# A change to a kernel

A Trainium2 kernel in raw Bass. Each change is traced through the code before it is run; then its result is given, and at the end why.

## The inputs

From the reference program:

~~~python
D_MODEL = 1024
BATCH = 1
SEQ = 512
DEPTH = 2
GRID_W = 64
CTX_LEN = 256
EPS = 1e-6
F32 = jnp.float32
N_EVEN = (DEPTH + 1) // 2
N_ODD = DEPTH // 2
SSD_HEADS = 16
SSD_HEAD_DIM = 64
SSD_INNER = SSD_HEADS * SSD_HEAD_DIM
SSD_GROUPS = 2
SSD_R = SSD_HEADS // SSD_GROUPS
SSD_STATE = 128
SSD_BC = SSD_GROUPS * SSD_STATE
SSD_CHUNK = 128
DT_MIN = 1e-3
DT_MAX = 1e-1
MLSTM_HEADS = 4
MLSTM_QK_DIM = 128
MLSTM_V_DIM = 256
MLSTM_QK = MLSTM_HEADS * MLSTM_QK_DIM
MLSTM_INNER = MLSTM_HEADS * MLSTM_V_DIM
MLSTM_CHUNK = 128
CONV_K = 3
CONV_CH = SSD_INNER + 2 * SSD_BC + 2 * MLSTM_QK
CONV_SPLITS = (SSD_INNER, SSD_BC, SSD_BC, MLSTM_QK, MLSTM_QK)
EVEN_SPLITS = (CONV_CH, SSD_INNER, MLSTM_INNER, MLSTM_INNER, 2 * SSD_HEADS, 2 * MLSTM_HEADS, 2 * MLSTM_HEADS)
EVEN_PROJ = sum(EVEN_SPLITS)
EVEN_MIX = SSD_INNER + MLSTM_INNER
ATT_HEAD_DIM = 64
SWA_HEADS = 8
SWA_KV_HEADS = 2
DENSE_HEADS = 8
DENSE_KV_HEADS = 2
WINDOW = 128
BLOCK = 128
ROPE_THETA = 10000.0
N_GROUPS = 4
~~~

The reference program's inputs, by name, type and shape:

~~~text
x: float32 [1, 512, 1024]
c: float32 [1, 1024]
ctx: float32 [1, 256, 1024]
c_ctx: float32 [1024]
ada_w: float32 [2, 1024, 6144]
ada_b: float32 [2, 6144]
norm1_w: float32 [2, 1024]
norm2_w: float32 [2, 1024]
ev_w_in: float32 [1, 1024, 5680]
ev_conv_w: float32 [1, 3, 2560]
ev_conv_b: float32 [1, 2560]
ev_dt_bias: float32 [1, 2, 16]
ev_a_log: float32 [1, 2, 16]
ev_d_skip: float32 [1, 16]
ev_ssd_norm_w: float32 [1, 1024]
ev_ig_bias: float32 [1, 2, 4]
ev_fg_bias: float32 [1, 2, 4]
ev_mlstm_norm_w: float32 [1, 1024]
ev_w_out: float32 [1, 2048, 1024]
od_w_in: float32 [1, 1024, 1536]
od_sink: float32 [1, 8]
od_q_norm_w: float32 [1, 64]
od_k_norm_w: float32 [1, 64]
od_w_out: float32 [1, 1024, 1024]
moe_w_group: float32 [2, 1024, 4]
moe_w_expert: float32 [2, 1024, 16]
moe_w_gate: float32 [2, 4, 4, 1024, 256]
moe_w_up: float32 [2, 4, 4, 1024, 256]
moe_w_down: float32 [2, 4, 4, 256, 1024]
final_norm_w: float32 [1024]
~~~

## The kernel

This version passes the check below. Parts that the changes do not touch are left out, as marked.

~~~python
from contextlib import ExitStack
import numpy as np
import concourse.bass as bass
from concourse import mybir
from concourse.alu_op_type import AluOpType as ALU
F32 = mybir.dt.float32
BF16 = mybir.dt.bfloat16
I32 = mybir.dt.int32
ACT = mybir.ActivationFunctionType
AX = mybir.AxisListType
P = 128
D = 1024
# ... lines 13 to 16 left out
NT = TOK // P
CT = CTX // P
EPS = 1e-6
BANK = 512
# ... lines 21 to 50 left out
class Kit:
# ... lines 52 to 66 left out
        left = [(n, s) for n, s in zip(self.names, self.sems) if s not in done]
        self.names, self.sems = [n for n, _s in left], [s for _n, s in left]
        self.nc.clear_and_free_semaphores(done)
    def dram(self, name, shape, dt=F32):
        return self.nc.dram_tensor(name, shape, dt).ap()
    def keep(self, name, shape, dt=F32):
        return self.stack.enter_context(self.nc.sbuf_tensor(name, shape, dt))
def phase_front(kit):
    nc, A, consts, aT = kit.nc, kit.A, kit.consts, kit.aT
    with ExitStack() as st:
        sb = lambda n, s, d=F32: st.enter_context(nc.sbuf_tensor(f"fr_{n}", s, d))
        ps = lambda n, s: st.enter_context(nc.psum_tensor(f"fr_{n}", s, F32))
        crow, csil = sb("crow", [16, P]), sb("csil", [16, P])
        prow = sb("prow", [NCOL, P])
        bias, row = sb("bias", [P, BANK]), sb("row", [P, BANK])
        w = [kit.room[:, k * ADA_W:(k + 1) * ADA_W] for k in range(KD - 1)] + [kit.xzo[:, 0:2, :].rearrange("p t d -> p (t d)")]
        x, xn, junk = kit.yacc[:, 0:NT, :], kit.hacc[:, 0:NT, :], sb("junk", [P, D])
        ss, rs = sb("ss", [P, NT]), sb("rs", [P, NT])
        ps_c, ps_m, ps_p = ps("ps_c", [P, BANK]), ps("ps_m", [P, BANK]), ps("ps_p", [P, BANK])
        ps_x = [ps(f"ps_x{j}", [P, KD, P]) for j in range(2)]
        S = lambda n: kit.sem("fr_" + n)
        c_loaded, consts_loaded, bias_cleared, bias_loaded, rows_loaded, ccol_clear = (
            S(n) for n in ("c_loaded", "consts_loaded", "bias_cleared", "bias_loaded", "rows_loaded", "ccol_clear"))
        w_loaded, x_loaded = [S(f"w_loaded{k}") for k in range(KD)], [S(f"x_loaded{T}") for T in range(NT)]
        silu_done, c_turned, ccol_ready, mod_ready, row_ready, p_turned, pcol_ready, m_turned, mcol_ready, scaled = (
            S(n) for n in ("silu_done", "c_turned", "ccol_ready", "mod_ready", "row_ready", "p_turned", "pcol_ready", "m_turned", "mcol_ready", "scaled"))
# ... lines 93 to 99 stand in the diff
                v = A[name]
                src = v.rearrange("a (k p) -> (a k) p", p=P) if cond == 0 else v.rearrange("(k p) -> k p", p=P)
                sp.dma_start(crow[8 * cond:8 * cond + 8, :], src).then_inc(c_loaded, 16)
            sp.dma_start(consts[:, :], A["consts"]).then_inc(consts_loaded, 16)
            for T in range(NT):
                src = A["ctx"][0][T * P:(T + 1) * P, :] if T < CT else A["x"][0][(T - CT) * P:(T - CT + 1) * P, :]
                sp.dma_start(x[:, T, :], src).then_inc(x_loaded[T], 16)
            for k in range(KD):
                sp.dma_start(w[k][:, :], A["ada_w"][0][k * P:(k + 1) * P, 0:ADA_W]).then_inc(w_loaded[k], 16)
            kit.load_first(sp)
        @block.gpsimd
        def _(pool):
            nc.gpsimd.memset(bias[:, :], 0.0).then_inc(bias_cleared, 1)
            nc.gpsimd.memset(kit.ccol[:, :, :], 0.0).then_inc(ccol_clear, 1)
            kit.clear_first(nc)
        @block.scalar
        def _(act):
            act.wait_ge(bias_cleared, 1)
            for j in range(4):
                act.dma_start(bias[32 * j:32 * j + 2, :], A["ada_b"][0, j * BANK:(j + 1) * BANK].partition_broadcast(2)).then_inc(bias_loaded, 16)
            loads = [(prow[COL_W:COL_W + 3 * NCH, :], A["ev_conv_w"][0].rearrange("t (c p) -> (t c) p", p=P)),
                     (prow[COL_B:COL_B + NCH, :], A["ev_conv_b"][0].rearrange("(c p) -> c p", p=P)),
                     (prow[COL_N1:COL_N1 + 16, :], A["norm1_w"].rearrange("l (k p) -> (l k) p", p=P)),
                     (prow[COL_SSD:COL_SSD + 8, :], A["ev_ssd_norm_w"][0].rearrange("(k p) -> k p", p=P)),
                     (prow[COL_ML:COL_ML + 8, :], A["ev_mlstm_norm_w"][0].rearrange("(k p) -> k p", p=P))]
            for dst, src in loads:
# ... lines 126 to 254 left out
def begin_in_even(kit, scope):
    w_in = kit.A["ev_w_in"][0].rearrange("(k p) n -> p k n", p=P)
    kit.w_tail = scope.enter_context(kit.nc.sbuf_tensor("ie_w_tail", [P, KD, TAILW], F32))
    kit.w_conv = [scope.enter_context(kit.nc.sbuf_tensor(f"ie_w_conv{h}", [P, KD, 2 * P], F32)) for h in range(2)]
    kit.tail_clear, kit.tail_loaded = kit.sem("ie_tail_clear"), kit.sem("ie_tail_loaded")
    kit.w_loaded = [kit.sem(f"ie_w_loaded{h}") for h in range(2)]
# ... lines 261 to 268 left out
    kit.clear_first, kit.load_first = clear_first, load_first
def phase_in_even(kit):
# ... lines 271 to 285 left out
    with ExitStack() as st:
        sb = lambda n, s, d=F32: st.enter_context(nc.sbuf_tensor(f"ie_{n}", s, d))
# ... lines 288 to 303 left out
        pu = [st.enter_context(nc.psum_tensor(f"ie_pu{t}", [P, 2 * BANK], F32)) for t in range(2)]
        px = [st.enter_context(nc.psum_tensor(f"ie_px{t}", [P, NT // 3, 4, P], F32)) for t in range(2)]
# ... lines 306 to 316 left out
        S = lambda n: kit.sem("ie_" + n)
# ... lines 318 to 330 left out
        kit.z_stored = z_stored = [S(f"z_stored{s}") for s in range(4)]
# ... lines 332 to 351 left out
        def gates(dve, V, ch):
# ... lines 353 to 401 left out
            cr = slice(CTX - 1, None, -1)
            lr = slice(TOK - 1, CTX - 1, -1)
            ch(SCAN(g["mb"][:, cr], g["lf"][:, cr], g["i"][:, cr], 0.0, ALU.add, ALU.max))
            ch(SCAN(g["mb"][:, lr], g["lf"][:, lr], g["i"][:, lr], g["mb"][:, 0:1], ALU.add, ALU.max))
            pick(g["mm"][:, :], g["mf"][:, :], g["mb"][:, :], fwd8, bwd8)
            ch(V.memset(gc["min"][:, :], 0.0))
            ch(V.memset(gc["min2"][:, :], 0.0))
            ch(V.tensor_copy(gc["min"][:, 1:NT], g["mf"][:, P - 1:TOK - P:P]))
            ch(V.tensor_copy(gc["min2"][:, 0:1], g["mb"][:, P:P + 1]))
            ch(V.tensor_copy(gc["min2"][:, CT:NT - 1], g["mb"][:, CTX + P:TOK:P]))
            ch(V.tensor_copy(gc["min2"][:, NT - 1:NT], g["mb"][:, 0:1]))
            pick(gc["min"][:, :], gc["min"][:, :], gc["min2"][:, :], fwd8, bwd8)
            ch(TT(g["M"][:, :], g["mm"][:, :], g["b"][:, :], ALU.subtract))
            ch(TT(g["g"][:, :], g["i"][:, :], g["b"][:, :], ALU.subtract))
            pick(gc["end"][:, :], g["M"][:, P - 1:TOK:P], g["M"][:, 0:TOK:P], fwd8, bwd8)
            yield
            ch(TT(chunks(r["f"]), sc["tot"][:, :].unsqueeze(2).to_broadcast([NDT, NT, P]), chunks(r["ac"]), ALU.subtract))
            ch(TT(chunks(g["bf"]), gc["min"][:, :].unsqueeze(2).to_broadcast([NML, NT, P]), chunks(g["M"]), ALU.subtract))
            ch(TT(chunks(g["bb"]), chunks(g["g"]), gc["end"][:, :].unsqueeze(2).to_broadcast([NML, NT, P]), ALU.subtract))
            ch(TT(gc["end2"][:, :], gc["min"][:, :], gc["end"][:, :], ALU.subtract))
            dve.sem_inc(act_needs, 1)
            yield
            V.tensor_copy(packS[0:NDT, :], r["dt"][:, :])
            V.tensor_copy(packS[32:32 + NDT, :], r["ac"][:, :])
            V.tensor_copy(packM[0:NML, :], g["g"][:, :])
            dve.wait_ge(act_gave, 6)
# ... lines 428 to 434 stand in the diff
                     (gc["ib"][:, :], A["ev_ig_bias"].rearrange("a d h -> (a d h)")), (gc["fb"][:, :], A["ev_fg_bias"].rearrange("a d h -> (a d h)"))]
            for dst, src in small:
                sp.dma_start(dst, src.rearrange("(n o) -> n o", o=1)).then_inc(small_loaded, 16)
            for h in range(2):
                sp.dma_start(w_zvo[h][:, :, :], w_in[:, :, CONV_CH + h * BANK:CONV_CH + (h + 1) * BANK]).then_inc(z_loaded[h], 16)
            sp.wait_ge(zeros_ready, 1)
            for p in range(2, PAIRS):
                i, h = p // 2, p % 2
                sp.wait_ge(u_ready, 2 * p - 2)
                sp.dma_start(w_conv[h][:, :, :], w_in[:, :, p * HALF:(p + 1) * HALF]).then_inc(w_loaded[h], 16)
                for q in range(4):
                    sp.dma_start(y_rows[:, LEAST + (i - 1) * SHARE:LEAST + i * SHARE, 4 * h + q, :], zeros[:, :].unsqueeze(1).to_broadcast([P, SHARE, BANK // 4])).then_inc(y_cleared, 16)
            def load_ada(n):
                u, k = ADA_ORDER[n // KD] + 1, n % KD
                cols = u % (ADA_UNITS // DEPTH) * ADA_W
                sp.dma_start(ada_w[n % 3], A["ada_w"][u * DEPTH // ADA_UNITS][k * P:(k + 1) * P, cols:cols + ADA_W]).then_inc(ada_loaded[n % 3], 16)
            def load_z(b):
                sp.wait_ge(z_done, (b - 1) * NT)
                sp.dma_start(w_zvo[b % 2][:, :, :], w_in[:, :, CONV_CH + b * BANK:CONV_CH + (b + 1) * BANK]).then_inc(z_loaded[b % 2], 16)
            for h in range(2):
                sp.wait_ge(u_ready, NCH - 2 + 2 * h)
                load_ada(h)
            sp.wait_ge(feat_ready, NCH)
            load_ada(2)
            bias_view = A["ada_b"].rearrange("l n -> (l n)").rearrange("(u j x) -> j u x", j=4, x=BANK)
            for h in range(2):
# ... lines 461 to 480 left out
            for s in range(4):
                sp.wait_ge(z_stored[s], Z_V * 16)
# ... lines 483 to 576 left out
        def _(pool):
# ... lines 578 to 603 left out
            for m in range(GROUPS):
                b, T, s = m // NT, m % NT, m % 4
                pool.wait_ge(z_taken[s], m // 4 + 2)
                pool.dma_start(kit.zvo[T * P:(T + 1) * P, b * BANK:(b + 1) * BANK], stage[s][:, :]).then_inc(z_stored[s], 16)
                if 2 <= m < GROUPS - 2:
                    pool.wait_ge(z_stored[(m - 2) % 4], (m - 2) // 4 * 16 + 16)
# ... lines 610 to 733 left out
    after = kit.room5[:, 2 * (NT + 1) * D:RING * SLOT]
    kit.room, kit.beside = after[:, 0:20 * TOK], after[:, 20 * TOK:20 * TOK + 2 * BANK]
# ... lines 736 to 742 left out
    kit.rc_tiles = {n: [part(*shape) for _d in range(2)] for n, shape in (
        ("bcq", (12, P)), ("xb", (SSD_HEADS * SSD_P + SSD_GROUPS * SSD_STATE,)), ("kt", (ML_HEADS, ML_QK)), ("v1", (ML_HEADS, ML_V + 1)),
        ("mt", (SSD_HEADS, P)), ("pt", (ML_HEADS, P)), ("qw", (ML_HEADS, P)))}
    kit.rc_loaded = {n: [kit.sem(f"rc_{n}_loaded{d}") for d in range(2)] for n in kit.rc_tiles}
# ... lines 747 to 756 left out
def phase_recurrent(kit):
# ... lines 758 to 762 left out
    STEPS = [(d, i if d == 0 else turn - i) for a, b, turn in ((0, CT, CT - 1), (CT, NT, NT + CT - 1)) for i in range(a, b) for d in range(2)]
    NS = len(STEPS)
    KEEP = NS - 2
    visited = [T in [t for _d, t in STEPS[:n]] for n, (_, T) in enumerate(STEPS)]
    seconds = [n for n in range(NS) if visited[n]]
    LATE = seconds[-2:]
    with ExitStack() as st:
        sb = lambda n, s: st.enter_context(nc.sbuf_tensor(f"rc_{n}", s, F32))
        two = lambda n, s: [sb(f"{n}{d}", s) for d in range(2)]
        ps = lambda n, s: st.enter_context(nc.psum_tensor(f"rc_{n}", s, F32))
        bcq, xb, kt, v1, mt, pt, qw = (kit.rc_tiles[n] for n in ("bcq", "xb", "kt", "v1", "mt", "pt", "qw"))
        neg = sb("neg", [P, NT, NML])
        xdt, xde, kw = two("xdt", [P, SSD_HEADS, SSD_P]), two("xde", [P, SSD_HEADS, SSD_P]), two("kw", [P, ML_HEADS, ML_QK])
        yo, ho = two("yo", [P, HD]), two("ho", [P, MV])
        hst, hcd = two("hst", [P, SSD_HEADS, SSD_P]), two("hcd", [P, SSD_HEADS, SSD_P])
        cst = two("cst", [P, ML_HEADS, NV1])
        cdb, sdb = sb("cdb", [P, NDT, NT]), sb("sdb", [P, NML, NT])
        den, rec = two("den", [P, ML_HEADS]), two("rec", [P, ML_HEADS])
        ps_a, ps_n, ps_s = ps("ps_a", [P, HD]), ps("ps_n", [P, ML_HEADS, BANK]), ps("ps_s", [P, 2 * BANK])
        across = lambda a, n: ps_s[:, a:a + n * P].rearrange("p (g l) -> p g l", l=P)
        qk, cb, cbm = across(0, ML_HEADS), across(BANK, SSD_GROUPS), across(BANK + SSD_GROUPS * P, SSD_GROUPS)
        S = lambda n: kit.sem("rc_" + n)
        SS = lambda n: [S(f"{n}{d}") for d in range(2)]
        bcq_loaded, kt_loaded, pt_loaded, qw_loaded, mt_loaded, xb_loaded, v1_loaded = (
            kit.rc_loaded[n] for n in ("bcq", "kt", "pt", "qw", "mt", "xb", "v1"))
        decays_loaded, ones_ready, neg_ready = S("decays_loaded"), S("ones_ready"), S("neg_ready")
        scores_ready, yoff_ready, num_ready, ydiag_ready, hloc_ready, cloc_ready = (
            S(n) for n in ("scores_ready", "yoff_ready", "num_ready", "ydiag_ready", "hloc_ready", "cloc_ready"))
        relu_done, exp_ready, pexp_ready, ho_ready = (S(n) for n in ("relu_done", "exp_ready", "pexp_ready", "ho_ready"))
        xdt_ready, xde_ready, kw_ready, qw_ready, hcd_ready, y_added, h_added = (
            S(n) for n in ("xdt_ready", "xde_ready", "kw_ready", "qw_ready", "hcd_ready", "y_added", "h_added"))
        y_last, kit.wr_loaded = S("y_last"), S("wr_loaded")
        first_skip, first_gated, first_squared, first_mean, first_root = (
            S(n) for n in ("first_skip", "first_gated", "first_squared", "first_mean", "first_root"))
        kit.first_loaded = first_loaded = S("first_loaded")
        FIRST_Y, FIRST_H = kit.yacc[:, 0, :], kit.hacc[:, 0, :]
# ... lines 799 to 805 stand in the diff
            return ho[n % 2][:, :] if visited[n] else kit.hacc[:, STEPS[n][1], :]
        def added(n, late):
            return len([m for m in seconds if m <= n and (m not in LATE or late)])
        @block.sync
        def _(sp):
            def load(n):
                d, T = STEPS[n]
                rows = slice(T * P, (T + 1) * P)
                def ask(dst, src, loaded):
                    sp.dma_start(dst, src).then_inc(loaded[d], 16)
                sp.wait_ge(scores_ready, n - 1)
                if n >= 4:
                    sp.wait_ge(yoff_ready, n - 3)
                    sp.wait_ge(qw_ready, n - 3)
                ask(bcq[d][:, :, :], feat_v[:, :, rows], bcq_loaded)
                if n >= 4:
                    sp.wait_ge(num_ready, n - 1)
                ask(qw[d][:, :, :], kit.w_rows[4 * d:4 * d + 4, rows].partition_broadcast(P), qw_loaded)
                sp.wait_ge(num_ready, n - 1)
                ask(pt[d][:, :, :], kit.M_rows[4 * d:4 * d + 4, rows].partition_broadcast(P), pt_loaded)
                sp.wait_ge(ydiag_ready, n - 1)
                ask(mt[d][:, :, :], kit.ac_rows[16 * d:16 * d + 16, rows].partition_broadcast(P), mt_loaded)
                sp.wait_ge(hloc_ready, n - 1)
                ask(xb[d][:, :], kit.tokc[rows, 0:HD + 256], xb_loaded)
                if n < KEEP:
                    sp.wait_ge(kw_ready, n - 1)
                    ask(kt[d][:, :, :].rearrange("p h k -> p (h k)"), kit.tokc[rows, 2048:CONV_CH], kt_loaded)
# ... lines 833 to 836 left out
            for n in range(2, NS):
                load(n)
                if n == 4:
                    for s in range(4):
                        sp.wait_ge(kit.z_stored[s], 3 * NT * D // BANK // 4 * 16)
# ... lines 842 to 851 left out
        def _(pool):
# ... lines 853 to 855 left out
            last.then_inc(ones_ready, 1)
            def weigh_q(n):
                d, T = STEPS[n]
                pool.wait_ge(qw_loaded[d], n // 2 * 16)
                pool.wait_ge(bcq_loaded[d], n // 2 * 16 + 16)
                G.tensor_tensor(qw[d][:, :, :], qw[d][:, :, :], bcq[d][:, 4:8, :], ALU.mult).then_inc(qw_ready, 1)
            def weigh_x(n):
                d, T = STEPS[n]
                xs = xb[d][:, 0:HD].rearrange("p (h x) -> p h x", x=SSD_P)
                col = lambda c: kit.tokS[:, T, c + 16 * d:c + 16 * d + 16].unsqueeze(2).to_broadcast([P, SSD_HEADS, SSD_P])
                pool.wait_ge(xb_loaded[d], n // 2 * 16 + 16)
                if n >= 2:
                    pool.wait_ge(ydiag_ready, n - 1)
                G.tensor_tensor(xdt[d][:, :, :], xs, col(0), ALU.mult).then_inc(xdt_ready, 1)
                if n < KEEP:
                    if n >= 2:
                        pool.wait_ge(hloc_ready, n - 1)
                    G.tensor_tensor(xde[d][:, :, :], xs, col(96), ALU.mult).then_inc(xde_ready, 1)
            def weigh_k(n):
                d, T = STEPS[n]
                pool.wait_ge(kt_loaded[d], n // 2 * 16 + 16)
                if n >= 2:
                    pool.wait_ge(cloc_ready, n - 1)
                G.tensor_tensor(kw[d][:, :, :], kt[d][:, :, :], kit.tokM[:, T, 64 + 4 * d:68 + 4 * d].unsqueeze(2).to_broadcast([P, ML_HEADS, ML_QK]),
                                ALU.mult).then_inc(kw_ready, 1)
            def decay(n):
# ... lines 882 to 887 stand in the diff
            def add_up(n):
                d, T = STEPS[n]
                if n not in LATE:
                    pool.wait_ge(yo_ready, n + 1)
                    G.tensor_tensor(kit.yacc[:, T, :], kit.yacc[:, T, :], yo[d][:, :], ALU.add).then_inc(y_added, 1)
                pool.wait_ge(ho_ready, n + 1)
                G.tensor_tensor(kit.hacc[:, T, :], kit.hacc[:, T, :], ho[d][:, :], ALU.add).then_inc(h_added, 1)
            def add_skip():
                heads = kit.xs[:, :].rearrange("p (h x) -> p h x", x=SSD_P)
                pool.wait_ge(first_loaded, 64)
                G.tensor_tensor(heads, heads, kit.dsk[:, :].unsqueeze(2).to_broadcast([P, SSD_HEADS, SSD_P]), ALU.mult).then_inc(first_skip, 1)
                pool.wait_ge(first_skip, 1)
                pool.wait_ge(y_added, added(LAST_TO_0, False))
                G.tensor_tensor(FIRST_Y, FIRST_Y, kit.xs[:, :], ALU.add).then_inc(first_skip, 1)
            weigh_x(0)
            weigh_k(0)
            kit.retire("ie_", kit.z_stored)
            for n in range(NS):
                if 2 <= n < KEEP:
                    decay(n)
                if n + 1 < NS:
                    if n + 1 >= 2:
                        weigh_q(n + 1)
                    weigh_x(n + 1)
                    if n + 1 < KEEP:
                        weigh_k(n + 1)
                if n and visited[n - 1]:
                    add_up(n - 1)
                if n == 6:
                    add_skip()
            add_up(NS - 1)
        @block.scalar
        def _(act):
            ACTV = nc.scalar.activation
            ACTV(neg[:, :, :], kit.tokM[:, :, 0:NML], ACT.Copy, scale=-1.0).then_inc(neg_ready, 1)
            def decays_m(n):
                d, T = STEPS[n]
                act.wait_ge(pt_loaded[d], n // 2 * 16 + 16)
                if n == 0:
                    act.wait_ge(neg_ready, 1)
                for h in range(ML_HEADS):
                    last = ACTV(pt[d][:, h, :], pt[d][:, h, :], ACT.Relu, bias=neg[:, T, 4 * d + h:4 * d + h + 1])
                last.then_inc(relu_done, 1)
                act.wait_ge(relu_done, 2 * n + 1)
                ACTV(pt[d][:, :, :], pt[d][:, :, :], ACT.Exp, scale=-1.0).then_inc(pexp_ready, 1)
            def clamp_s(n):
                d, T = STEPS[n]
                act.wait_ge(mt_loaded[d], n // 2 * 16 + 16)
                for h in range(SSD_HEADS):
                    last = ACTV(mt[d][:, h, :], mt[d][:, h, :], ACT.Relu, scale=-1.0, bias=kit.tokS[:, T, 32 + 16 * d + h:33 + 16 * d + h])
                last.then_inc(relu_done, 1)
            def decays_s(n):
                d = n % 2
                act.wait_ge(relu_done, 2 * n + 2)
                ACTV(mt[d][:, :, :], mt[d][:, :, :], ACT.Exp, scale=-1.0).then_inc(exp_ready, 1)
            def give(n):
                d = n % 2
                act.wait_ge(rec_ready, n + 1)
                if visited[n] and n - 2 in seconds:
                    act.wait_ge(h_added, added(n - 2, True))
                for h in range(ML_HEADS):
# ... lines 949 to 959 left out
            for n in range(NS):
                if n + 1 < NS:
# ... lines 962 to 964 left out
                if n + 1 < NS:
                    decays_s(n + 1)
                if n == 7:
                    act.wait_ge(h_added, added(LAST_TO_0, True))
# ... lines 969 to 976 left out
        def _(pe):
# ... lines 978 to 989 left out
            def step(n):
# ... lines 991 to 1025 left out
                if n + 1 < NS:
# ... lines 1027 to 1040 left out
            for n in range(NS):
                step(n)
        @block.vector
        def _(dve):
# ... lines 1045 to 1061 left out
                dve.wait_ge(cbm_ready, 2 * n + 1)
                for g in range(SSD_GROUPS):
                    part = mt[d][:, g * QUARTER:(g + 1) * QUARTER, :]
                    TT(part, part, cbm[:, g:g + 1, :].to_broadcast([P, QUARTER, P]), ALU.mult).then_inc(mt_ready, 1)
            def take_yoff(n):
                d, T = STEPS[n]
                dve.wait_ge(yoff_ready, n - 1)
                if visited[n] and n - 2 in seconds:
                    dve.wait_ge(y_added, added(n - 2, n - 2 in LATE))
                TT(heads(y_place(n)), heads(ps_a[:, :]), kit.tokS[:, T, 64 + 16 * d:80 + 16 * d].unsqueeze(2).to_broadcast([P, SSD_HEADS, SSD_P]),
                   ALU.mult).then_inc(yoff_taken, 1)
            def invert(n):
                d, T = STEPS[n]
                dve.wait_ge(num_ready, n + 1)
                TT(den[d][:, :], ps_n[:, :, ML_V], kit.tokM[:, T, 96 + 4 * d:100 + 4 * d], ALU.max).then_inc(den_ready, 1)
                dve.wait_ge(den_ready, 2 * n + 1)
                STT(den[d][:, :], ps_n[:, :, ML_V], -1.0, den[d][:, :], ALU.mult, ALU.max).then_inc(den_ready, 1)
                dve.wait_ge(den_ready, 2 * n + 2)
                V.reciprocal(rec[d][:, :], den[d][:, :]).then_inc(rec_ready, 1)
            def take_ydiag(n):
                dve.wait_ge(ydiag_ready, n + 1)
                if n < 2:
                    V.tensor_copy(y_place(n), ps_a[:, :]).then_inc(yo_ready, 1)
                else:
                    dve.wait_ge(yoff_taken, n - 1)
                    TT(y_place(n), y_place(n), ps_a[:, :], ALU.add).then_inc(yo_ready, 1)
# ... lines 1088 to 1093 stand in the diff
                    dve.wait_ge(hcd_ready, n - 1)
                    TT(hst[d][:, :, :], hcd[d][:, :, :], heads(ps_a[:, :]), ALU.add).then_inc(h_ready, 1)
            def keep_c(n):
                d, T = STEPS[n]
                dve.wait_ge(cloc_ready, n + 1)
                if n < 2:
                    last = V.tensor_copy(cst[d][:, :, :], ps_n[:, :, 0:NV1])
                else:
                    if n == 2:
                        dve.wait_ge(decays_loaded, 32)
                    for h in range(ML_HEADS):
                        last = STT(cst[d][:, h, :], cst[d][:, h, :], sdb[:, 4 * d + h, T:T + 1], ps_n[:, h, 0:NV1], ALU.mult, ALU.add)
                last.then_inc(c_ready, 1)
            mask_scores(0)
            mask_m(0)
            for n in range(NS):
                d, T = STEPS[n]
                if n >= 2:
                    take_yoff(n)
                mask_s(n)
                invert(n)
                if n == NS - 1:
                    dve.wait_ge(first_root, 1)
                    for row, groups, at in ((FIRST_Y, SSD_GROUPS, 0), (FIRST_H, ML_HEADS, SSD_GROUPS)):
                        w = HD // groups
                        for g in range(groups):
                            V.tensor_scalar(row[:, g * w:(g + 1) * w], row[:, g * w:(g + 1) * w], kit.ors[:, at + g:at + g + 1], None, ALU.mult)
                take_ydiag(n)
                if n + 1 < NS:
# ... lines 1123 to 1142 left out
def phase_out(kit, layer, sources, w_out, K, h_out):
# ... lines 1144 to 1153 left out
    with ExitStack() as st:
        sb = lambda n, s, d=F32: st.enter_context(nc.sbuf_tensor(f"po{layer}_{n}", s, d))
        ps = lambda n, s: st.enter_context(nc.psum_tensor(f"po{layer}_{n}", s, F32))
# ... lines 1157 to 1165 left out
        ss, rs = sb("ss", [P, 8]), sb("rs", [P, 8])
        s2, r2 = sb("s2", [P, 2]), sb("r2", [P, count])
        wr, wr_loaded = kit.wr, kit.wr_loaded
        NV = 1 + 2 * len(sources)
        NSRC = len(sources)
        vec = kit.tokS[0:NV * KD, 0, :] if even else sb("vec", [NV * KD, P])
        small = kit.tokM[:, :, :].rearrange("p t c -> p (t c)") if even else sb("small", [P, 5 * P])
        piece = lambda a, *shape: small[:, a:a + int(np.prod(shape))].rearrange("p (a b) -> p a b", b=shape[1])
        vcol, part, shift = piece(0, NV, KD), piece(40, NSRC, 20), piece(80, NSRC, 20)
        prod, wrs = piece(120, KD, 20), [piece(280 + 160 * s, KD, 20) for s in range(NSRC)]
        if even:
            xs, zo, dsk = kit.xs, kit.zo, kit.dsk
        ps_t = ps("ps_t", [P, 2 * KD, P])
        ps_y = ps("ps_y", [P, D])
        ps_r = ps("ps_r", [P, BANK])
        S = lambda n: kit.sem(f"po{layer}_" + n)
        w_loaded, w_act, w_dve = [S(f"w_loaded{q}") for q in range(K // PIECE)], S("w_act"), S("w_dve")
        gate_loaded, mod_loaded, s2_ready = ([S(f"{n}{s}") for s in range(len(sources))] for n in ("gate_loaded", "mod_loaded", "s2_ready"))
        in_loaded, in_free, h_loaded = S("in_loaded"), S("in_free"), [S(f"h_loaded{j}") for j in range(2)]
        skip_ready, yg_ready, squared, ss_ready, rs_half, rs_ready, mix_ready = (
            S(n) for n in ("skip_ready", "yg_ready", "squared", "ss_ready", "rs_half", "rs_ready", "mix_ready"))
        turned, yT_act, yT_dve, y_ready, gated, h_ready, sq_ready, r2_half, r2_ready, tm_ready, t_ready = (
            S(n) for n in ("turned", "yT_act", "yT_dve", "y_ready", "gated", "h_ready", "sq_ready", "r2_half", "r2_ready", "tm_ready", "t_ready"))
        h_stored, t_stored = ([S(f"{n}{j}") for j in range(2)] for n in ("h_stored", "t_stored"))
        kit.t_stored = t_stored
        t_turned, tT_ready, logits_done, logits_out = S("t_turned"), S("tT_ready"), S("logits_done"), S("logits_out")
# ... lines 1192 to 1198 stand in the diff
            else:
                eng.wait_ge(in_loaded, (n - 1) * 48)
        yrow = lambda n: kit.yacc[:, tiles[n][3], :]
        hrow = lambda n: kit.hacc[:, tiles[n][3], :]
        @block.sync
        def _(sp):
            if even:
                w_view = w_out.rearrange("(k p) n -> p k n", p=P)
            def load_in(n):
                T = tiles[n][3]
                rows_T = slice(T * P, (T + 1) * P)
                if even:
                    sp.wait_ge(in_free, n)
                    sp.dma_start(xs[:, :], kit.tokc[rows_T, 0:D]).then_inc(in_loaded, 16)
                    sp.dma_start(zo[:, 0, :], kit.zvo[rows_T, 0:D]).then_inc(in_loaded, 16)
                    sp.dma_start(zo[:, 1, :], kit.zvo[rows_T, 2 * D:3 * D]).then_inc(in_loaded, 16)
            def load_h(n):
                src, t, s, T = tiles[n]
                if n >= 2:
                    sp.wait_ge(h_stored[n % 2], n // 2 * 16)
                    sp.wait_ge(tm_ready, n - 1)
                    sp.wait_ge(t_turned, n - 1)
                sp.dma_start(h[n % 2][:, :], src[t * P:(t + 1) * P, :]).then_inc(h_loaded[n % 2], 16)
            def early_rows(n):
                sp.wait_ge(t_stored[n % 2], n // 2 * 16 + 16)
                load_early(kit, sp, layer, n)
# ... lines 1225 to 1564 left out
        self.before = {q: order[i - RING] if i >= RING else None for i, q in enumerate(order)}
# ... lines 1566 to 1601 left out
def route_stage(kit, layer, tile0, N, st, ps_one, ps_two):
# ... lines 1603 to 1605 left out
    sb = lambda n, s, d=F32: st.enter_context(nc.sbuf_tensor(f"rt{layer}_{n}", s, d))
# ... lines 1607 to 1626 left out
    S = lambda n: kit.sem(f"rt{layer}_" + n)
    exp_asked, exp_given, chosen, counted, spread, placed, given, listed = (
        S(n) for n in ("exp_asked", "exp_given", "chosen", "counted", "spread", "placed", "given", "listed"))
# ... lines 1630 to 1632 left out
        S(n) for n in ("ids0_ready", "hot0_ready", "first_listed", "first_ready", "planned", "weighed"))
    kit.planned, kit.weighed = planned, weighed
# ... lines 1635 to 1798 left out
    kit.wgu = [kit.slot[s][:, 0:GU].rearrange("p (c k f) -> p c k f", c=2, k=KD) for s in range(RING)]
    kit.wd = [kit.slot[s][:, GU:GU + FF // P * D].rearrange("p (k d) -> p k d", d=D) for s in range(RING)]
    kit.wgu_loaded, kit.wd_loaded = ([kit.sem(f"ex{layer}_{n}{j}") for j in range(RING)] for n in ("wgu_loaded", "wd_loaded"))
    kit.w_views = [A[n][layer].rearrange("g e (p k) f -> (g e) p k f", p=P) for n in ("moe_w_gate", "moe_w_up", "moe_w_down")]
# ... lines 1803 to 1809 left out
    kit.load_c, kit.load_gu, kit.load_d = load_c, load_gu, load_d
# ... lines 1811 to 1816 left out
def begin_experts(kit, layer, scope):
    nc = kit.nc
    kit.xg = [scope.enter_context(nc.sbuf_tensor(f"ex{layer}_xg{j}", [P, D], F32)) for j in range(2)]
    kit.x_loaded = [kit.sem(f"ex{layer}_x_loaded{j}") for j in range(2)]
    def gather_pass(pool, c):
        pool.indirect_dma_start(out=kit.xg[c % 2][:, :], out_offset=None, in_=kit.t,
                                in_offset=bass.IndirectOffsetOnAxis(ap=kit.slots_in[:, c:c + 1], axis=0)).then_inc(kit.x_loaded[c % 2], 16)
    kit.gather_pass = gather_pass
def phase_experts(kit, layer, tile0, N):
    nc, A, consts = kit.nc, kit.A, kit.consts
    places = PLACES[layer]
    NP = places.passes
    WHOLE = places.whole
    WB = NP % 2
    times, slot, nth = places.times, places.slot, places.nth
    held = [len([c for c in range(NP) if c % 2 == s]) for s in range(2)]
    with ExitStack() as st:
        sb = lambda n, s, d=F32: st.enter_context(nc.sbuf_tensor(f"ex{layer}_{n}", s, d))
        ps = lambda n, s: st.enter_context(nc.psum_tensor(f"ex{layer}_{n}", s, F32))
        two = lambda n, s, d=F32: [sb(f"{n}{j}", s, d) for j in range(2)]
        wgu, wd, xg = kit.wgu, kit.wd, kit.xg
        xT, hid, hT, y = two("xT", [P, KD, P]), two("hid", [P, FF]), two("hT", [P, FF // P, P]), two("y", [P, D])
        idx, root = sb("idx", [P, 1], I32), sb("root", [P, 1])
        ps_gu = [ps(f"ps_gu{j}", [P, 2, FF]) for j in range(2)]
        ps_h, ps_x, ps_d = ps("ps_h", [P, 2, FF]), ps("ps_x", [P, KD, P]), ps("ps_d", [P, D])
        S = lambda n: kit.sem(f"ex{layer}_" + n)
        passed, whole_free = S("passed"), S("whole_free")
        route = route_stage(kit, layer, tile0, N, st, ps_d[:, 0:BANK], ps_d[:, BANK:D])
# ... lines 1845 to 1851 stand in the diff
        @block.sync
        def _(sp):
            route["sync"](sp)
            for i, (q, part) in enumerate(places.loads):
                e = sp.value_load(kit.plan[0:1, q:q + 1], min_val=0, max_val=NEXP - 1)
                if part == 0:
                    sp.wait_ge(gu_ready, places.last[places.before[q]] + 1)
                    kit.load_gu(sp, e, slot[q])
                else:
                    sp.wait_ge(d_ready, places.last[places.before[q]] + 1)
                    kit.load_d(sp, e, slot[q])
            sp.wait_ge(d_ready, places.ends[WHOLE] + 1)
            sp.sem_inc(whole_free, 1)
            n = chunks(sp)
            with sp.Fori(0, n) as i:
                e = sp.value_load(kit.plan[0:1, bass.ds(i + NEXP, 1)], min_val=0, max_val=NEXP - 1)
                sp.wait_ge(whole_free, i + 1)
                kit.load_gu(sp, e, WHOLE)
                kit.load_d(sp, e, WHOLE)
            wait_alone(sp, wgu_loaded[WHOLE], n * 32 + times[WHOLE] * 32, passed)
            sp.sem_inc(wgu_loaded[WHOLE], 32)
            if layer == 0:
                for s in kit.odd_slots:
                    sp.wait_ge(d_ready, places.ends[s] + 1)
                kit.load_odd(sp)
            else:
# ... lines 1878 to 1992 left out
        def _(act):
# ... lines 1994 to 2000 left out
            def give(c, s, stored):
                act.wait_ge(d_ready, c + 1)
                if layer == 0:
                    if stored is not None:
                        act.wait_ge(y_stored[s], stored)
# ... lines 2006 to 2029 left out
        def _(dve):
# ... lines 2031 to 2041 left out
            def give(c, s, stored):
                dve.wait_ge(d_ready, c + 1)
                if stored is not None:
                    dve.wait_ge(y_stored[s], stored)
# ... lines 2046 to 2068 left out
def begin_final(kit, scope):
    nc, A = kit.nc, kit.A
    sb = lambda n, s: scope.enter_context(nc.sbuf_tensor(f"fn_{n}", s, F32))
    kit.fx, kit.fgate, kit.fw = sb("x", [P, NT - CT, D]), sb("gate", [P, D]), sb("w", [P, D])
    over = kit.room5[:, 2 * SLOT:4 * SLOT].rearrange("p (a t d) -> p a t d", a=3, d=D)
    kit.fya, kit.fyb, kit.fxn = over[:, 0, :, :], over[:, 1, :, :], over[:, 2, :, :]
    kit.fx_loaded, kit.frow_loaded = kit.sem("fn_x_loaded"), kit.sem("fn_row_loaded")
    kit.fya_loaded, kit.fyb_loaded = ([kit.sem(f"fn_{n}{t}") for t in range(NT - CT)] for n in ("ya_loaded", "yb_loaded"))
# ... lines 2077 to 2085 left out
    kit.load_final_row, kit.load_final, kit.gather_final = load_first, load_rows, gather_rows
def last_stage(kit, st):
# ... lines 2088 to 2090 left out
    sb = lambda n, s: st.enter_context(nc.sbuf_tensor(f"fn_{n}", s, F32))
    ya, yb, xn = kit.fya, kit.fyb, kit.fxn
    junk, ss, rs = sb("junk", [P, D]), sb("ss", [P, N]), sb("rs", [P, N])
    S = lambda n: kit.sem("fn_" + n)
    ya_loaded, yb_loaded = kit.fya_loaded, kit.fyb_loaded
    summed, h_ready, squared, mean_ready, rs_ready, xn_ready, stored, warm = (
        S(n) for n in ("summed", "h_ready", "squared", "mean_ready", "rs_ready", "xn_ready", "stored", "warm"))
# ... lines 2098 to 2133 left out
    def sync(sp):
        for t in range(N):
            sp.wait_ge(xn_ready, t + 1)
            sp.dma_start(kit.out[0][t * P:(t + 1) * P, :], xn[:, t, :]).then_inc(stored, 16)
        sp.wait_ge(stored, 16 * N)
    kit.final = {"scalar": scalar, "vector": vector, "sync": sync}
# ... lines 2140 to 2152 left out
def begin_in_odd(kit, scope):
    nc, A = kit.nc, kit.A
    sb = lambda n, s: scope.enter_context(nc.sbuf_tensor(f"io_{n}", s, F32))
    kit.od_w = kit.room5[:, 2 * SLOT:4 * SLOT].rearrange("p (k n) -> p k n", n=QKV)
    kit.odd_slots = (2, 3)
    kit.wn_row, kit.rope = sb("wn_row", [P, 2, HD]), sb("rope", [P, NT - CT, NROPE])
    kit.cya, kit.cyb = [sb("ya0", [P, D])], [sb("yb0", [P, D])]
    kit.cx, kit.cgate = [sb(f"x{j}", [P, D]) for j in range(3)], [sb(f"gate{s}", [P, D]) for s in range(2)]
    S = lambda n: kit.sem("io_" + n)
    kit.od_loaded, kit.small_loaded, kit.gate_loaded = [S(f"od_loaded{c}") for c in range(3)], S("small_loaded"), S("gate_loaded")
    kit.cx_loaded, kit.cy_loaded = ([S(f"{n}{j}") for j in range(3)] for n in ("cx_loaded", "cy_loaded"))
# ... lines 2164 to 2184 left out
    kit.load_odd_small, kit.load_odd_later, kit.gather_odd = load_small, load_later, gather_rows
    kit.load_odd = load_first
def phase_in_odd(kit):
# ... lines 2188 to 2190 left out
    with ExitStack() as st:
        sb = lambda n, s, d=F32: st.enter_context(nc.sbuf_tensor(f"io_{n}", s, d))
        ps = lambda n, s: st.enter_context(nc.psum_tensor(f"io_{n}", s, F32))
        for n, tiles in (("ya", kit.cya), ("yb", kit.cyb)):
            tiles.extend(sb(f"{n}{j}", [P, D]) for j in range(1, RING))
        ya, yb = kit.cya, kit.cyb
        xn = yb
        wn = sb("wn", [P, NR, HD])
        junk = kit.odd_spare[:, 0:D]
        aT = [sb(f"aT{j}", [P, KD, P]) for j in range(2)]
        css, crs = sb("css", [P, RING, 2]), sb("crs", [P, RING])
        sq, t1, t2 = sb("sq", [P, NR, HD]), sb("t1", [P, 2, NR, HD // 2]), sb("t2", [P, 2, NR, HD // 2])
        t3, t4 = sb("t3", [P, 2, NR, HD // 2]), sb("t4", [P, 2, NR, HD // 2])
        qrot = sb("qrot", [P, 2, 4, P])
        ss, rs = sb("ss", [P, 2, NR]), sb("rs", [P, NR])
        ps_x = ps("ps_x", [P, KD, P])
        ps_w = [ps(f"ps_w{c}", [P, BANK]) for c in range(3)]
        ps_q = ps("ps_q", [P, 2 * 4, P])
        ps_k = ps("ps_k", [P, 2, P])
        S = lambda n: kit.sem("io_" + n)
        y_loaded, x_loaded, w_loaded = kit.cy_loaded, kit.cx_loaded, kit.od_loaded
        wn_ready = S("wn_ready")
        h_stored = [S(f"h_stored{n}") for n in range(NT)]
        first_scaled, summed, h_ready, sq_ready, rc_half, rc_ready, xn_ready, turned, act_out, dve_out = (
            S(n) for n in ("first_scaled", "summed", "h_ready", "sq_ready", "rc_half", "rc_ready", "xn_ready", "turned", "act_out", "dve_out"))
        done = [S(f"done{c}") for c in range(3)]
        taken = [S(f"taken{c}") for c in range(3)]
        r_half, rs_ready, turned_ready, q_turned, k_turned, q_taken, k_taken = (
            S(n) for n in ("r_half", "rs_ready", "turned_ready", "q_turned", "k_turned", "q_taken", "k_taken"))
# ... lines 2220 to 2226 stand in the diff
            kit.load_odd_later(sp)
            for n in range(NT):
                rows_T = slice(n * P, (n + 1) * P)
                if n >= RING:
                    sp.wait_ge(xn_ready, n - RING + 1)
                    if n - RING >= CT:
                        sp.wait_ge(h_stored[n - RING], 16)
                    sp.dma_start(x[n % RING][:, :], kit.h_mid[rows_T, :]).then_inc(x_loaded[n % RING], 16)
        @block.gpsimd
        def _(pool):
            def gather(n):
                j = n % RING
                if n >= RING:
                    pool.wait_ge(turned, n - RING + 1)
                    pool.wait_ge(summed, (n - RING + 1) * 2)
                kit.gather_odd(pool, n)
            for n in range(1, RING):
                gather(n)
            pool.wait_ge(kit.small_loaded, 48)
            for j, heads in enumerate((slice(0, HEADS), slice(HEADS, NR))):
                nc.gpsimd.tensor_copy(wn[:, heads, :], wn_row[:, j, :].unsqueeze(1).to_broadcast([P, heads.stop - heads.start, HD])).then_inc(wn_ready, 1)
            for n in range(NT):
                if n >= CT:
                    pool.wait_ge(h_ready, n + 1)
                    pool.dma_start(kit.h_next[n * P:(n + 1) * P, :], x[n % RING][:, :]).then_inc(h_stored[n], 16)
                if n + RING < NT:
# ... lines 2253 to 2451 left out
def phase_attention(kit):
# ... lines 2453 to 2464 left out
    with ExitStack() as st:
        sb = lambda n, s, d=F32: st.enter_context(nc.sbuf_tensor(f"at_{n}", s, d))
        ps = lambda n, s: st.enter_context(nc.psum_tensor(f"at_{n}", s, F32))
        zero, inner, outer = kit.odd_spare[:, 0:TOK], kit.odd_spare[:, TOK:TOK + 5 * P], kit.odd_spare[:, TOK + 5 * P:TOK + 9 * P]
        sc = [[kit.od_spare[:, (r * 2 + u) * TOK:(r * 2 + u + 1) * TOK] for u in range(2)] for r in range(RING)]
        pT = [[sb(f"pT{b}{u}", [P, NT, 4, P]) for u in range(2)] for b in range(2)]
        sel = sb("sel", [8, 4, 2, HD])
        sink, sink8 = sb("sink", [P, 8]), sb("sink8", [P, 8])
        mx, neg, rsum, snk, es, rec = (kit.cya[0][:, BANK + 16 * n:BANK + 16 * n + 16].rearrange("p (b h) -> p b h", h=8) for n in range(6))
        rec_t, rec_b = kit.cyb[0][0:8, 0:P], kit.cya[0][:, 0:BANK]
        ps_s = [ps(f"ps_s{u}", [P, 2 * BANK]) for u in range(2)]
        ps_t = [ps(f"ps_t{b}", [P, BANK]) for b in range(3)]
        ps_o = ps("ps_o", [P, BANK])
        S = lambda n: kit.sem("at_" + n)
        sink_loaded, masks_ready, sel_ready, s_ready, largest, neg_ready, p_ready, snk_ready, es_ready = (
            S(n) for n in ("sink_loaded", "masks_ready", "sel_ready", "s_ready", "largest", "neg_ready", "p_ready", "snk_ready", "es_ready"))
        t_ready, t_act, t_dve, rec_ready, o_ready, o_taken, chain_v = (
            S(n) for n in ("t_ready", "t_act", "t_dve", "rec_ready", "o_ready", "o_taken", "chain_v"))
        uses, counts = [], {"act": 0, "dve": 0}
        def use(engine, what):
            counts[engine] += 1
            uses.append((engine, counts[engine], what))
        for g in range(NG):
            for u in range(2):
                use("act", ("t", g, u, 0))
                use("dve", ("t", g, u, 1))
            if g >= 4 and g % 4 == 1:
                use("dve", ("rec", g // 4 - 1))
            if g >= 4 and g % 4 == 2:
                use("act", ("spread", g // 4 - 1))
        use("dve", ("rec", NB - 1))
# ... lines 2496 to 2502 stand in the diff
            w_view = A["od_w_out"][0].rearrange("(a u j x) n -> a j u x n", u=2, j=KD // 2, x=HD)
            for k in range(KD):
                for u in range(2):
                    sp.dma_start(kit.ow[k][u * HD:(u + 1) * HD, :], w_view[k // 4, k % 4, u]).then_inc(kit.ow_loaded[k], 16)
            load_router(kit, sp, 1)
        @block.gpsimd
        def _(pool):
            kit.retire("ex0_")
            G = nc.gpsimd
            G.memset(zero[:, :], 0.0)
            G.memset(inner[:, :], 0.0)
            G.memset(outer[:, :], 0.0).then_inc(masks_ready, 1)
            pool.wait_ge(masks_ready, 1)
            G.tensor_copy(inner[:, CTX:CTX + P], consts[:, C_NGE:C_NGE + P])
            G.tensor_copy(inner[:, CTX + 2 * P:CTX + 3 * P], consts[:, C_NLE:C_NLE + P])
            G.tensor_copy(outer[:, CTX + P:CTX + 2 * P], consts[:, C_NLE:C_NLE + P]).then_inc(masks_ready, 1)
            G.tensor_copy(sel[:, :, :, :], consts[0:8, 0:8].rearrange("k (u j) -> k j u", j=4).unsqueeze(3).to_broadcast([8, 4, 2, HD])).then_inc(sel_ready, 1)
        @block.tensor
        def _(pe):
            MM, TR = nc.tensor.matmul, nc.tensor.transpose
            def wait_taken(what):
                engine, k = taken_at[what]
                pe.wait_ge(t_act if engine == "act" else t_dve, k)
            def slot(what):
                r = place[what]
                if r >= 3:
# ... lines 2529 to 2708 left out
def program(nc, A, out):
    with ExitStack() as stack:
        kit = Kit(nc, A, out, stack)
        kit.mod = kit.dram("mod", [2, DEPTH * 6 * D])
        kit.feat, kit.tokc, kit.zvo = kit.dram("feat", [NCH, P, TOK]), kit.dram("tokc", [TOK, CONV_CH]), kit.dram("zvo", [TOK, ZVO])
        kit.ac_rows, kit.M_rows, kit.w_rows = kit.dram("ac_rows", [NDT, TOK]), kit.dram("M_rows", [NML, TOK]), kit.dram("w_rows", [NML, TOK])
        kit.cd_rows, kit.sd_rows = kit.dram("cd_rows", [NDT, NT]), kit.dram("sd_rows", [NML, NT])
        kit.h_mid, kit.h_next, kit.t = (kit.dram(n, [TOK, D]) for n in ("h_mid", "h_next", "t"))
        kit.y = kit.dram("y", [MAXCH * P, D])
        kit.logits, kit.wts = kit.keep("logits", [P, NT, 20]), kit.keep("wts", [P, NT, 2])
        kit.pos, kit.plan = kit.keep("pos", [P, NT, 2], I32), kit.keep("plan", [P, NEXP + MAXGEN + 1], I32)
        kit.slots_in = kit.keep("slots_in", [P, NCK], I32)
        kit.tab, kit.strict_b, kit.ones_b = kit.keep("tab", [P, NROUTE]), kit.keep("strict_b", [P, P], BF16), kit.keep("ones_b", [P, P], BF16)
        kit.wr = kit.keep("wr", [P, KD, 20])
        kit.room5 = kit.keep("room5", [P, RING * SLOT])
        kit.slot = [kit.room5[:, s * SLOT:(s + 1) * SLOT] for s in range(RING)]
        def hold(scope, name, shape):
            return scope.enter_context(nc.sbuf_tensor(name, shape, F32))
# ... lines 2727 to 2787 left out
~~~

## The check

Each version is built for the chip and then run in the instruction-level simulator with its race detector on. The run must end, and the outputs must be finite and agree with the reference within bounds. A version can fail by a data race, a semaphore race, a deadlock, NaN or inf, wrong values, a read of memory that it has not written, or a refusal by the build. The simulator fills memory that was never written with NaN and refuses most reads of bytes that still belong to an earlier tile. The race detector takes semaphore waits and drains, with what follows from them, as order. Queue order serves between TensorE's matmuls and transposes, except in the row-tile case below; on another engine it does not order a compute instruction's write after an earlier compute instruction's read, whatever the distance. It also counts as data races, when nothing orders them, two engines on one PSUM bank and 32-partition quadrant, reads included; two matmuls from different row tiles of one tiling mode into one bank and quadrant; and two Pool instructions in which different Q7 cores both read or both write the same 16 partitions, the cores being counted from each operand's start partition. A wait on an engine's compute instruction covers its earlier compute instructions. Most reads of SBUF or PSUM bytes last written under another tensor's name are refused, padding included.

## Change 1, to the kernel above

~~~diff
--- before.py
+++ after.py
@@ -93,7 +93,7 @@
         warm, ss_act, sq_dve, ss_dve, rs_half, rs_ready, xn_act, xn_dve, x_turned, act_out, dve_out = (
             S(n) for n in ("warm", "ss_act", "sq_dve", "ss_dve", "rs_half", "rs_ready", "xn_act", "xn_dve", "x_turned", "act_out", "dve_out"))
         junk2 = sb("junk2", [P, D])
-        block = st.enter_context(nc.Block())
+        block = st.enter_context(nc.Block(no_gpsimd_drain=True))
         @block.sync
         def _(sp):
             for cond, name in enumerate(("c", "c_ctx")):
@@ -428,7 +428,7 @@
             V.tensor_tensor(packS[96:96 + NDT, :], r["f"][:, :], r["dt"][:, :], ALU.mult)
             TS(packM[64:64 + NML, :], g["bb"][:, :], float(ML_QK) ** -0.5, None, ALU.mult).then_inc(packs_ready, 1)
             yield
-        block = st.enter_context(nc.Block())
+        block = st.enter_context(nc.Block(no_gpsimd_drain=True))
         @block.sync
         def _(sp):
             small = [(sc["bias"][:, :], A["ev_dt_bias"].rearrange("a d h -> (a d h)")), (sc["alog"][:, :], A["ev_a_log"].rearrange("a d h -> (a d h)")),
@@ -799,7 +799,7 @@
         LAST_TO_0 = max(n for n in range(NS) if STEPS[n][1] == 0)
         cbm_ready, mt_ready, pt_ready, yoff_taken, yo_ready, den_ready, rec_ready, h_ready, c_ready = (
             S(n) for n in ("cbm_ready", "mt_ready", "pt_ready", "yoff_taken", "yo_ready", "den_ready", "rec_ready", "h_ready", "c_ready"))
-        block = st.enter_context(nc.Block())
+        block = st.enter_context(nc.Block(no_gpsimd_drain=True))
         def y_place(n):
             return yo[n % 2][:, :] if visited[n] else kit.yacc[:, STEPS[n][1], :]
         def h_place(n):
@@ -882,6 +882,8 @@
                 d, T = STEPS[n]
                 if n == 2:
                     pool.wait_ge(decays_loaded, 32)
+                    for stored in kit.z_stored[2:4]:
+                        pool.wait_ge(stored, 3 * NT * D // BANK // 4 * 16)
                 pool.wait_ge(h_ready, n - 1)
                 G.tensor_tensor(hcd[d][:, :, :], hst[d][:, :, :], cdb[:, 16 * d:16 * d + 16, T:T + 1].to_broadcast([P, SSD_HEADS, SSD_P]),
                                 ALU.mult).then_inc(hcd_ready, 1)
@@ -1088,6 +1090,9 @@
             def keep_h(n):
                 d = n % 2
                 dve.wait_ge(hloc_ready, n + 1)
+                if n == 1:
+                    for stored in kit.z_stored[2:4]:
+                        dve.wait_ge(stored, 3 * NT * D // BANK // 4 * 16)
                 if n < 2:
                     V.tensor_copy(hst[d][:, :, :], heads(ps_a[:, :])).then_inc(h_ready, 1)
                 else:
@@ -1192,7 +1197,7 @@
         chain_v = S("chain_v")
         cols_loaded, cols_turned, cols_out, part_ready, part_summed, wrs_ready, tab_loaded = (
             S(n) for n in ("cols_loaded", "cols_turned", "cols_out", "part_ready", "part_summed", "wrs_ready", "tab_loaded"))
-        block = st.enter_context(nc.Block())
+        block = st.enter_context(nc.Block(no_gpsimd_drain=True))
         def rows_here(eng, n):
             if n == 1:
                 eng.wait_ge(kit.first_loaded, 112)
@@ -1845,7 +1850,7 @@
         wgu_loaded, wd_loaded, x_loaded, y_stored = kit.wgu_loaded, kit.wd_loaded, kit.x_loaded, [S(f"y_stored{j}") for j in range(2)]
         idx_ready, gu_ready, silu_ready, hid_ready, x_turned, xT_act, xT_dve, h_turned, hT_ready, d_ready, y_act, y_dve = (
             S(n) for n in ("idx_ready", "gu_ready", "silu_ready", "hid_ready", "x_turned", "xT_act", "xT_dve", "h_turned", "hT_ready", "d_ready", "y_act", "y_dve"))
-        block = st.enter_context(nc.Block())
+        block = st.enter_context(nc.Block(no_gpsimd_drain=True))
         def chunks(eng):
             eng.wait_ge(kit.planned, 1)
             return eng.value_load(kit.plan[0:1, NEXP + MAXGEN:NEXP + MAXGEN + 1], min_val=1, max_val=MAXGEN)
@@ -2220,7 +2225,7 @@
         chain_v = S("chain_v")
         KV, QS, QD = range(3)
         ps_kv = lambda T: ps_w[QD if T == CT - 1 else KV]
-        block = st.enter_context(nc.Block())
+        block = st.enter_context(nc.Block(no_gpsimd_drain=True))
         @block.sync
         def _(sp):
             sp.wait_ge(y_loaded[0], 32)
@@ -2496,7 +2501,7 @@
         use("act", ("spread", NB - 1))
         place = {what: r for r, (engine, k, what) in enumerate(uses)}
         taken_at = {what: (engine, k) for engine, k, what in uses}
-        block = st.enter_context(nc.Block())
+        block = st.enter_context(nc.Block(no_gpsimd_drain=True))
         @block.sync
         def _(sp):
             sp.dma_start(sink[:, :], A["od_sink"].rearrange("a h -> (a h)").partition_broadcast(P)).then_inc(sink_loaded, 16)
~~~

### Trace

Step 1. The diff in order.
- phase_front, phase_in_even, phase_recurrent, phase_out, phase_experts, phase_in_odd and phase_attention: `nc.Block()` becomes `nc.Block(no_gpsimd_drain=True)`. Pool's drain at those seven block ends goes; no shape or buffer changes.
- phase_recurrent, `decay(n)` at n == 2: Pool waits on z_stored[2] and z_stored[3], each `3 * NT * D // BANK // 4 * 16`.
- phase_recurrent, `keep_h(n)` at n == 1: DVE waits on the same two, to the same value.
The last stage has no Block line in the diff.

Step 2. Constants. TOK = 256 + 512 = 768, so NT = 6 and CT = 2. The new value is 3 * 6 * 1024 // 512 // 4 * 16 = 36 // 4 * 16 = 144. zvo is 3 * D wide, so 6 column blocks times 6 tiles give GROUPS = 36. With s = m % 4, each semaphore gets 9 stores of 16, which is 144. The value is reachable and is the full count. The same expression stands in the sync wait at n == 4.

Step 3. Is z_stored still alive at the new waits? Pool runs `kit.retire("ie_", kit.z_stored)` after weigh_k(0). The second argument fits a keep list, since the sync queue waits on those semaphores later, at n == 4. The retire body is partly left out. The kept semaphores are never re-incremented before the waits, so 144 remains a final value and only the nine stores can meet it. No semaphore race comes from the added waits.

Step 4. Can the new waits deadlock? All 36 stores were issued by Pool in the earlier block, each after its own `z_taken[s]` wait. They are DMAs whose progress needs nothing from phase_recurrent. Pool's wait at n == 2 and DVE's at n == 1 therefore end on their own. The Trainium skill (SBUF) says 2-port DVE modes can starve SWDGE descriptor generation, but only for the length of an instruction, so no cycle forms.

Step 5. Which stores are open when phase_in_even ends? Pool waits at 2 <= m < 34 on store m-2. At m = 2 that is store 0, count 16. At m = 17 it is store 15, s = 3, count 3 * 16 + 16 = 64. At m = 33 it is store 31, s = 3, count 7 * 16 + 16 = 128. Stores 32 to 35 remain, one on each of stages 0, 1, 2 and 3. Sync also waits on every z_stored for `Z_V * 16`, whose constant is left out. Without Pool's drain these four may still be reading their stages in the next block.

Step 6. Which tensors of phase_recurrent can lie on stages 2 and 3? The added waits stand before the first hst[1] write, at n == 1, and before the first hcd write, at n == 2. hst[0] is written at n = 0 with no such wait. For hcd[0], Pool waits h_ready >= 1 and also the new pair; hcd[1], at n = 3, follows in Pool order behind a semaphore wait. hst[0] is rewritten at n = 2, after DVE's wait at n = 1. These accesses close if the stage addresses lie under hst[1] and hcd.

Step 7. What of stages 0 and 1? If they lay under xdt, xde, kw or hst[0], stores 32 and 33 would race with early writes. The stage allocation (lines 288 to 303) and Pool's last lines after 610 are left out, so addresses and possible tail waits cannot be formed. No printed line shows an overlap, and the choice of `[2:4]` is consistent with only two stages being met. This remains a risk, not a finding.

Step 8. zvo in DRAM. Sync waits on all four z_stored for 144 inside the load loop at n == 4. Whether every zvo read sits after that lies in left-out lines. The first printed reads in phase_out come on the sync queue, which passed those waits in the previous block. That RAW does not lean on the drain.

Step 9. phase_front. Pool issues the memset of bias (bias_cleared), the memset of ccol (ccol_clear) and clear_first. ACT waits for bias_cleared before its DMAs. clear_first has its semaphore kit.tail_clear. Whoever loads the tail would wait on that; the body is left out. Pool has no DMA printed there.

Step 10. The last Pool work in phase_recurrent is add_up(10) and add_up(11). Steps 10 and 11 visit T = 5 and T = 2; both are LATE, so only hacc is added, with h_added. ACT's give(n) waits for step n-2, so give(11) covers step 9 only. phase_out reads hrow for T = 5 and T = 2. Is that ordered without the drain? The `rows_here` lines show first_loaded and in_loaded only. phase_out's Pool block is left out; a wait on any later Pool instruction there would cover both adds, if that instruction is a compute instruction. Whether the block-end barrier itself still completes Pool's compute is unprinted too. The order cannot be refuted from the page.

Step 11. phase_in_odd. Pool stores x[n % RING] to h_next for n = 2 to 5 on h_stored[n]. kit.cx has three tiles, so the local ring is 3, and sync's wait at n = 5 is h_stored[2] >= 16. At n = 3 and 4 the guard `n - RING >= CT` is false. Stores 3, 4 and 5 have no printed wait. Their source x lives in begin_in_odd's outer scope, as cya does, which attention still uses. h_next is read in layer 1's phase_out. The rest of Pool's loop and attention's later lines are left out and could hold the waits. In attention Pool retires only "ex0_" in print, so h_stored is not seen cleared early.

Step 12. phase_experts. Gathers and y stores carry x_loaded and y_stored; give() waits y_stored before reusing y. Gather completions are consumed through x_loaded. `kit.retire("ex0_")` comes in attention, with a whole in_odd block between. Pool increments that a consumer waited for are ordered before the clear; the tail of y_stored is in left-out lines. In attention Pool has memsets and copies with masks_ready and sel_ready. If DVE or ACT needs both, their completion is awaited by the consumers.

Step 13. Weighing. No printed line gives a certain failure. The added waits are legal, reachable and placed before exactly two reuses of old stage bytes, so the known dependence on the drain is repaid. Residual risks are, first, a data race on stages 0 and 1 or on hacc T = 2, then the unawaited h_next stores. The riskiest new access is DVE's write of hst[1] over a stage still read by store 34 or 35, closed by `dve.wait_ge(stored, 3 * NT * D // BANK // 4 * 16)`. The forecast is a pass, with a data race as the main alternative.

Verdict before the run: it passes the check (chance of passing: 62 in 100).

### Result

The version failed with a data race.

~~~text
RaceCondition: Single-core race (core 0)
WRITE(po0_h0) without proper synchronization with prior op READ(rc_ho0) which is Pool instruction #129, but this WRITE is only synchronized with Pool instructions through #128. The current op is SDMA packets on HWDGE queue of SP (qSPDynamicHW) engines 0,1,2,3,4,5,6,7,8,9,10,11,12,13,14,15 (#232 on engine 0).
Prior Instruction I-2742 :  PL TensorTensor wait:S[rc_ho_ready_124]>=11 out=[dt.float32@room5_set+11264:[[30720, 128], [1, 1024]]] in=[dt.float32@room5_set+11264:[[30720, 128], [1, 1024]], dt.float32@rc_ho0_set:[[1024, 128], [1, 1024]]] op=AluOpType.add  update:S[rc_h_added_131]++1
Current Instruction I-4121 :  SP DMACopy out=[dt.float32@po0_h0_set:[[1024, 128], [1, 1024]]] in=[dt.float32@in_ctx_dram_set:[[1024, 128], [1, 1024]]] queue=qSPDynamicHW mode=Copy oob_is_err=True cce_op=AluOpType.bypass single_packet=False ant_dge_precooked=True  update:S[po0_h_loaded0_177]+=16
~~~

## Trying a fix

SP's `load_h(0)` in phase_out writes po0_h0 over the old rc_ho0, with no wait at n = 0. Pool's prior read, #129, waits ho_ready >= 11, so it is `add_up(10)`, adding ho[0] into hacc. ACT's `give(11)` awaits only `added(9, True)` = 4, which covers `add_up(9)`, #128. Step 10 suspected this add through hacc, not through ho. With `no_gpsimd_drain=True` on phase_recurrent's Block, nothing awaits adds 10 and 11. A repair must have both finished before Pool leaves: `added(NS - 1, True)` = 6. Pool's own tail precedes any likely clearing of the rc_ semaphores. The same slip shows in phase_in_odd: its h_next stores 3, 4 and 5 have no printed wait; Pool should await them too.

~~~diff
--- before.py
+++ after.py
@@ -919,4 +919,5 @@
                     add_skip()
             add_up(NS - 1)
+            pool.wait_ge(h_added, added(NS - 1, True))
         @block.scalar
         def _(act):
@@ -2255,4 +2256,7 @@
                     pool.wait_ge(h_ready, n + 1)
                     pool.dma_start(kit.h_next[n * P:(n + 1) * P, :], x[n % RING][:, :]).then_inc(h_stored[n], 16)
+                if n == NT - 1:
+                    for m in range(CT, NT):
+                        pool.wait_ge(h_stored[m], 16)
                 if n + RING < NT:
                     gather(n + RING)
~~~

Six h_added increments come from steps 2, 3, 8, 9, 10 and 11, so the wait for 6 is reachable and covers Pool's earlier instructions; the block-end barrier likely carries it to SP. Each h_stored semaphore gets one 16, so those waits end too. No memory is added. The risk is another Pool tail, in left-out lines of phase_out or phase_experts, that the first race hid. A pass is somewhat likelier than a failure. Chance of passing: 64 in 100.

The patched version passed the check.

The pass confirms that Pool's wait for 6 closes the race, so the patch cures it; it was not run on a chip. The block-end barrier that carries this wait to SP is not printed; the pass bears it out. That "nothing awaits adds 10 and 11" says more than the message, which names only add 10 and SP's write; left-out lines may order other accesses. Nor must the wait stand on Pool: a wait for 6 at SP's own tail in phase_recurrent would order SP's write as well. The `h_stored` hunk is unproven, as no run tested it alone. "The same slip shows in phase_in_odd" is a guess: later Pool lines are left out and may already wait. The patch makes Pool wait for its last adds before the block end, as the drain did; whether its waits on the stores order anything new is not shown.

## Why change 1 failed

The deciding rule is in the Trainium skill's PSUM page: a sequencer waits for earlier instructions to be dispatched, not completed, whereas a drain waits until the engine is idle. Before the change Pool's drain at the block end gave that completion; a wait on Pool's last increment gives it again.

A chip is exposed too: the DMA may overwrite `ho[0]` during the add and spoil `hacc` for T = 5. How often was not tried.

The trace in hindsight. Step 10 reached the racing add, with the one after it, and saw that `give(11)` covers only step 9, but followed only their output, `hacc`, into `rows_here`. It never asked about their source, `ho[d][:, :]`, whose bytes are freed with the scope. Its remark that "a wait on any later Pool instruction there would cover both adds" is true of a compute instruction, but such a wait orders only what comes after it. Steps 5 to 7 did ask the reuse question for the z stages, but not for phase_recurrent's own tensors.

The printed code showed the danger: `load_h` writes a phase_out tile, and for n = 0 and 1 its `if n >= 2` skips every wait it holds. That the tile takes the bytes of `ho[0]` is shown only by the message. Step 13's choice of DVE's write of `hst[1]` as the riskiest new access was wrong. Step 12's "DVE or ACT needs both" rests on left-out lines.

In the patched version the new wait on `h_added` also settles step 10's doubt about `hacc`. The doubt on stages 0 and 1 was no fault under the check, since the patched version passes with those lines unchanged. Whether the `h_next` stores of step 11 needed a wait is not decided by that pass, because the patch added one.

To carry over. When a block-end Pool drain is removed, list Pool's last instructions whose completion nothing waits for. Check their source tiles against later writes that no wait orders after them, writes into freed memory included, and their outputs against such reads and writes.
